# A change to a kernel

A Trainium2 kernel in raw Bass. Each change is traced through the code before it is run; then its result is given, and at the end why.

## The inputs

From the reference program:

~~~python
D_MODEL = 1024
BATCH = 1
SEQ = 256
DEPTH = 1
CHUNK = 64
N_MEM = 256
EPS = 1e-6
SB_HEADS = 8
SB_HEAD_DIM = 64
SB_WIDTH = SB_HEADS * SB_HEAD_DIM
SB_Q_BLOCK = 128
GDN_HEADS = 4
GDN_HEAD_DIM = 128
GDN_WIDTH = GDN_HEADS * GDN_HEAD_DIM
CONV_WIDTH = 4
X_HEADS = 4
X_HEAD_DIM = D_MODEL // X_HEADS
PEER_HEADS = 8
PEER_KEYS = 128
PEER_EXPERTS = PEER_KEYS * PEER_KEYS
PEER_TOPK = 16
PEER_QDIM = 256
PEER_TOKEN_BLOCK = 128
IN_SPLIT_SIZES = (SB_WIDTH, SB_WIDTH, SB_WIDTH, GDN_WIDTH, GDN_WIDTH, GDN_WIDTH, GDN_WIDTH,
                  GDN_HEADS, GDN_HEADS, D_MODEL, D_MODEL)
IN_COLS = 3 * SB_WIDTH + 4 * GDN_WIDTH + 2 * GDN_HEADS + 2 * D_MODEL
DEPTH_2 = 2
D_FF = 2816
NSA_HEADS = 8
NSA_KV_GROUPS = 2
HEAD_DIM = 64
NSA_WIDTH = NSA_HEADS * HEAD_DIM
KV_WIDTH = NSA_KV_GROUPS * HEAD_DIM
CMP_BLOCK = 32
CMP_STRIDE = 16
CMP_HIDDEN = 128
SLC_BLOCK = 64
RATIO = SLC_BLOCK // CMP_STRIDE
SLC_TOP_N = 16
WINDOW = 512
Q_BLOCK = 128
FORCE_BONUS = 1e4
CONV_K = 3
def setup_inputs(seed=0):
    out = dict(first_inputs(seed))
    for name, value in second_inputs(seed + 1).items():
        if name != "x":
            out[name + "_2"] = value
    return out
def setup_inputs(seed=0):
    import zlib
    import numpy as np
    out = dict(_drawn_inputs(seed))
    spreads = {}
    factors = {'g_cross': 3.41,
     'l0_cmp_pe_k_2': 8.0,
     'l1_ffn1_post_g_2': 2.889,
     'l1_w_dec1_2': 8.0,
     'l1_w_dec2_2': 8.0,
     'l1_k_k_2': 2.915,
     'l1_lnx_b_2': 5.228,
     'l1_ffn2_pre_g_2': 3.286,
     'l1_ffn2_post_g_2': 4.484}
    for name, (base, spread) in spreads.items():
        noise = np.random.default_rng([zlib.crc32(name.encode()), seed]).standard_normal(out[name].shape)
        drawn = base * np.exp(spread * noise) if base else spread * noise
        out[name] = __import__('jax').numpy.asarray(drawn.astype(out[name].dtype))
    for name, factor in factors.items():
        out[name] = (out[name] * factor).astype(out[name].dtype)
    return out
~~~

## The kernel

This version passes the check below. Parts that the changes do not touch are left out, as marked.

~~~python
from contextlib import ExitStack
import numpy as np
import concourse.bass as bass
from concourse import mybir
F32 = mybir.dt.float32
F32R = mybir.dt.float32r
U32 = mybir.dt.uint32
ACT = mybir.ActivationFunctionType
ALU = mybir.AluOpType
AX = mybir.AxisListType
P = 128
D = 1024
T = 256
KT = D // P
TB = T // P
EPS = 1e-6
# ... lines 17 to 20 left out
PEER_HEADS, PEER_KEYS, TOPK = 8, 128, 16
EXPERTS = PEER_KEYS * PEER_KEYS
JOBS = PEER_HEADS * 2
D_FF = 2816
FT = D_FF // P
NSA_HEADS, NSA_GROUPS, NSA_DIM = 8, 2, 64
NSA_REP = NSA_HEADS // NSA_GROUPS
# ... lines 28 to 34 left out
LNX_EPS = 640 * EPS
NEG = -1e30
CLAMP = -1e20
RING = 4
# ... lines 39 to 44 stand in the diff
MISC = CONST_ROWS.index("misc")
assert MISC == len(CONST_ROWS) - 1
HEAD_SELECT = 64
# ... lines 48 to 57 left out
COLUMN_AT = {}
# ... lines 59 to 83 left out
    for tb in range(TB):
# ... lines 85 to 88 left out
    for times, at in EPS_AT.items():
# ... lines 90 to 98 left out
        self.bank, self.names = bank, {}
# ... lines 100 to 110 left out
        self.engine, self.semaphore, self.count = engine, semaphore, 0
    def did(self, instruction):
        instruction.then_inc(self.semaphore, 1)
        self.count += 1
    def settle(self):
        self.engine.wait_ge(self.semaphore, self.count)
class Weights:
    def __init__(self, nc, ctx, dram):
        sb = lambda name, slots, dtype: ctx.enter_context(nc.sbuf_tensor(name, [P, slots, CHUNK], dtype))
# ... lines 120 to 161 left out
class Kernel:
# ... lines 163 to 172 left out
        self.ps = ctx.enter_context(nc.psum_tensor("ps", [P, 8, 512], F32))
# ... lines 174 to 184 left out
    def const(self, name):
        return self.consts[:, CONST_ROWS.index(name), :]
    def column(self, name, tile):
        at, _ = COLUMN_AT[name]
        return self.columns[:, at + tile:at + tile + 1]
    def eps(self, times=1):
        return self.const("misc")[:, EPS_AT[times]:EPS_AT[times] + 1]
# ... lines 192 to 205 left out
def load_and_norm(k, mem):
    S, stale = k.stage()
    with ExitStack() as ctx:
        squares, root = k.sbuf(ctx, "squares", KT, T), k.sbuf(ctx, "root", T)
        table_load = k.sbuf(ctx, "table_load", 1)
# ... lines 211 to 255 left out
def keep_warm(k, pe, n, bank):
    for _ in range(n):
        pe.matmul(k.ps[:, bank, 0:T], k.const("identity"), k.consts[:, 0:2, :].rearrange("p a n -> p (a n)"),
                  start=True, stop=True)
class LateBranch:
    def __init__(self, k, v, own):
        self.k, self.v, self.own = k, v, own
# ... lines 263 to 278 left out
def token_chunk(k, pe, moving, n, width):
    tiles, count = k.w.arrived(pe, width), CHUNK // width
    per_output = KT // count
    output, at = n // per_output, n % per_output
    for i in range(count):
        t = count * at + i
        for tb in range(TB):
# ... lines 286 to 290 left out
        last = product(pe, k.ps[:, bank, 0:T], tiles[:, t, :], moving[:, t, :], start=t == 0, stop=t == KT - 1)
    last.then_inc(k.w.used, 1)
def project_residual(k, parts, gain, after, tokens=None, make=None):
    S, stale = k.stage()
    first = k.w.taken + (make.chunks if make else 0)
    base = 4 if make else 0
    with ExitStack() as ctx:
        squares, root = k.sbuf(ctx, "squares", KT, T), k.sbuf(ctx, "root", TB)
        table_load = k.sbuf(ctx, "table_load", 1)
        with k.nc.Block() as block:
# ... lines 301 to 307 left out
            def _(act):
# ... lines 309 to 311 left out
                for i in range(KT):
# ... lines 313 to 315 left out
                    act.activation(squares[:, i, :], k.x[:, i, :], ACT.Square).then_inc(S["squares_ready"], 1)
# ... lines 317 to 374 left out
class NsaHeads:
# ... lines 376 to 381 left out
    SCORES_AHEAD, AHEAD, BEHIND, RING = 3, 2, 2, 8
    def __init__(self, k, ctx, m):
        sb = lambda name, *shape: k.sbuf(ctx, name, *shape)
        self.k, self.m = k, m
        self.first = k.w.taken
        self.squares, self.scale = sb("squares", KT, T), sb("inverse_rms", 2, T)
        self.by_token, self.table_load = sb("inverse_rms_tokens", TB), sb("table_load", 1)
# ... lines 389 to 398 left out
    def at(self, i):
        h, tb = self.items[i]
# ... lines 401 to 416 left out
    def tensor(self, pe, S):
# ... lines 418 to 440 left out
        def compressed(t):
            if t == 0:
                pe.wait_ge(S["gelus"], 2)
# ... lines 444 to 457 left out
        def cmp_scores(j):
            pe.wait_ge(S["copied"], self.ring(self.QUERIES + max(j, 1)) + 1)
            for tb in range(TB):
                for g in range(NSA_GROUPS):
                    half, at = slice(64 * g, 64 * g + 64), 16 * (NSA_REP * tb + j)
# ... lines 463 to 496 left out
        late_parts_tensor(k, pe, front, m["parts"], self.squares, 7)
# ... lines 498 to 507 left out
                last = product(pe, k.ps[:, self.ring(i) % 4, 0:T], tiles[:, t, :], m["parts"][:, t, :], start=t == 0,
                               stop=t == KT - 1)
# ... lines 510 to 538 left out
    def scalar(self, act, S):
        k, m, p, front = self.k, self.m, self.p, Front(S)
        high = m["parts"].high
        def exps(i):
            h, tb, g, j, keys, half, tok = self.at(i)
            act.wait_ge(S["max_ready"], i + 1)
            for b in range(2):
                part = p[:, i % self.RING, T * b:T * b + keys]
# ... lines 547 to 557 left out
        for i in range(NSA_CHUNKS):
# ... lines 559 to 566 left out
            if i in self.HIDDEN:
                kv = self.HIDDEN.index(i)
                act.wait_ge(S["hidden_ready"], kv + 1)
                if kv == 0:
                    act.activation(self.hidden[:, :, :],
                                   k.ps[:, 7, 0:NSA_GROUPS * N_CMP].rearrange("p (g n) -> p g n", n=N_CMP),
                                   ACT.Gelu_apprx_tanh).then_inc(S["gelus"], 1)
                else:
# ... lines 575 to 579 left out
                    last.then_inc(S["gelus"], 1)
# ... lines 581 to 605 left out
    def vector(self, v, S, own):
        k, m, p, top, total, front = self.k, self.m, self.p, self.top, self.total, Front(S)
        pos, TAPS = m["pos"], CMP_STRIDE
        parts = m["parts"]
# ... lines 610 to 628 left out
        def totals(i):
            v.wait_ge(S["exps_ready"], i + 1)
            v.tensor_scalar(total[:, i, :], total[:, i, :], 1e-30, None, ALU.max).then_inc(S["totals"], 1)
        def inverses(i):
            v.wait_ge(S["totals"], i + 1)
            v.reciprocal(total[:, i, :], total[:, i, :]).then_inc(S["inverses"], 1)
        def gated(i):
            h, tb, g, j, keys, half, tok = self.at(i)
            v.wait_ge(S["inverses"], i + 1)
            for b in range(2):
                part = p[:, i % self.RING, T * b:T * b + keys]
# ... lines 640 to 642 left out
        def compressed_shifted():
            v.wait_ge(S["cmp_scores_ready"], self.N)
            for tb in range(TB):
                far = k.const("misc")[:, N_CMP * tb:N_CMP * tb + N_CMP]
                for g in range(NSA_GROUPS):
                    at = NSA_HEADS * tb + NSA_REP * g
# ... lines 649 to 657 left out
            for tb in range(TB):
                at = slice(NSA_HEADS * tb, NSA_HEADS * tb + NSA_HEADS)
# ... lines 660 to 701 left out
        for tb in range(TB):
# ... lines 703 to 766 left out
class RwkvNorm:
# ... lines 768 to 771 left out
        self.k, self.m, self.parts = k, m, parts
        sb = lambda name, *shape: k.sbuf(ctx, name, *shape)
        self.squares, self.spread = sb("head_squares", KT, T), sb("spread", RW_HEADS, RW_DIM)
# ... lines 775 to 801 left out
    def scalar(self, act, S):
        k, m, y, norm = self.k, self.m, self.k.xn, self.norm
        for q in range(4):
            pair = slice(2 * q, 2 * q + 2)
            act.wait_ge(S["centred"], q + 1)
            act.activation(self.squares[:, pair, :], self.bank(q), ACT.Square).then_inc(S["head_squares"], 1)
# ... lines 808 to 856 left out
def project_late(k, gain, parts, make, banks=(0, 1, 2, 3), sum_bank=4):
    S, stale = k.stage()
    first = k.w.taken + make.chunks
    with ExitStack() as ctx:
        squares, root = k.sbuf(ctx, "squares", KT, T), k.sbuf(ctx, "root", T)
        table_load = k.sbuf(ctx, "table_load", 1)
        with k.nc.Block() as block:
# ... lines 864 to 869 left out
            def _(act):
# ... lines 871 to 876 left out
                for i in range(KT):
                    act.wait_ge(k.w.used, first + i + 1)
                    act.activation(squares[:, i, :], k.ps[:, banks[i % 4], 0:T], ACT.Square).then_inc(S["squares_ready"], 1)
# ... lines 880 to 925 left out
def project_in(k, m, mem, mem_parts):
    S, stale = k.stage()
# ... lines 928 to 938 left out
    with k.nc.Block() as block:
# ... lines 940 to 947 left out
        def _(pe):
# ... lines 949 to 952 left out
                    last = product(pe, k.ps[:, bank, 0:T], tiles[:, t, :], m["parts"][:, t, :], start=t == 0,
                                   stop=t == KT - 1)
                    if t == KT - 1:
                        last.then_inc(k.w.used, 1)
            for i in range(3, ALL):
# ... lines 958 to 977 left out
                feature_tiles(k, pe, ring(i) % 4, m["parts"], k.w.arrived(pe))
                if i == SUMS_AFTER:
# ... lines 980 to 983 left out
                    for t in range(KT):
                        pe.matmul(norm_bank(t), k.const("ones"), sq[:, t, :], start=True, stop=True)\
                          .then_inc(S["sums"], 1)
        @block.vector
        def _(v):
# ... lines 989 to 1016 left out
            def normalise(i):
                if i == SUMS_AFTER + 1:
                    for t in range(KT):
                        v.wait_ge(S["sums"], KT if t % 2 == 0 else t + 1)
# ... lines 1021 to 1055 left out
                v.tensor_tensor(m["parts"].low[:, t, :], k.xn[:, t, :], m["parts"].high[:, t, :].bitcast(F32),
                                ALU.subtract).then_inc(S["parts_ready"], 1)
# ... lines 1058 to 1078 left out
        def _(act):
# ... lines 1080 to 1084 left out
            for i in range(COPIED):
# ... lines 1086 to 1090 left out
                if i == MEM_SQUARES:
                    act.wait_ge(k.consts_loaded, 32)
                    for half in range(2):
                        part = slice(4 * half, 4 * half + 4)
                        act.activation(sq[:, part, :], mem[:, part, :], ACT.Square).then_inc(S["mem_squares"], 1)
# ... lines 1096 to 1104 left out
                if i == BA_LAST + 1:
# ... lines 1106 to 1110 left out
                    act.activation(a[:, 2], a[:, 2], ACT.Ln, bias=1.0).then_inc(S["softplus_log"], 1)
            for i in range(COPIED, Z):
                act.wait_ge(k.w.used, first + i + 1)
                act.activation(m["z"][:, i - COPIED, :], k.ps[:, ring(i) % 4, 0:T], ACT.Silu).then_inc(S["activated"], 1)
                k.w.round_high(act, first + i + 1)
            act.wait_ge(S["convolved"], CONV)
            for group in range(3):
                part = y[:, 4 * group:4 * group + 4, :]
                act.activation(part, part, ACT.Silu).then_inc(S["silu"], 1)
            for group in range(2):
                act.wait_ge(S["silu"], group + 1)
                act.activation(sq[:, 4 * group:4 * group + 4, :], y[:, 4 * group:4 * group + 4, :],
                               ACT.Square).then_inc(S["squares"], 1)
            act.wait_ge(S["beta_in"], 1)
            act.activation(m["beta"][:, :, :], m["beta"][:, :, :], ACT.Sigmoid)
            for i in range(Z, ALL):
# ... lines 1127 to 1130 left out
                if i == SUMS_AFTER + 1:
                    act.wait_ge(S["eps_added"], KT)
                    act.activation(sq[:, :, :], sq[:, :, :], ACT.Sqrt).then_inc(S["roots"], 1)
# ... lines 1134 to 1141 left out
def stick_breaking(k, m):
    S, stale = k.stage()
    H, SEG, SKEW = SB_HEADS, 3 * P, 3
    with ExitStack() as ctx:
# ... lines 1146 to 1149 left out
        table_load = k.sbuf(ctx, "table_load", 1)
        def half(h):
            return slice(64 * (h % 2), 64 * (h % 2) + 64)
        with k.nc.Block() as block:
# ... lines 1154 to 1157 left out
            def _(pe):
                def sums(h):
# ... lines 1160 to 1192 left out
            def _(act):
# ... lines 1194 to 1200 left out
                for h in range(H):
                    act.wait_ge(S["exps"], h + 1)
                    act.activation(w[:, h, :], w[:, h, :], ACT.Ln, bias=1.0).then_inc(S["log_ready"], 1)
# ... lines 1204 to 1256 left out
def invert_tensor(k, pe, S, lt, x, u, pc, groups):
    n, size = (LEVELS - 1) * groups, u.shape[2]
    def product_step(i):
        g, level = i % groups, 1 + i // groups
        if i < groups:
            pe.wait_ge(S["inverse_started"], min(i + 3, groups))
        else:
            pe.wait_ge(S["inverse_updated"], i - groups + 1)
# ... lines 1265 to 1275 left out
    for i in range(n):
# ... lines 1277 to 1282 left out
        for h in range(size):
            if level < LEVELS - 1:
                for q, part in enumerate(HALVES):
                    at = slice(64 * h + 32 * q, 64 * h + 32 * q + 32)
                    pe.matmul(k.ps[part, 3 * (i % 2) + 1, at], u[:, g, h, part], block_columns(pc[:, i % 2, h, :], level, 0),
                              start=True, stop=True)
                for q, part in enumerate(HALVES):
                    at = slice(64 * h + 32 * q, 64 * h + 32 * q + 32)
# ... lines 1291 to 1303 left out
    for bank in (1, 4):
# ... lines 1305 to 1312 left out
def invert_vector(k, v, S, x, u, pc, groups, negative=False):
# ... lines 1314 to 1326 left out
    for i in range(n):
# ... lines 1328 to 1331 left out
        if level < LEVELS - 1:
            for odd, (dst, bank) in enumerate(((x, 1), (u, 2))):
                part = level_columns(dst[:, g, :, :], level, odd)
# ... lines 1335 to 1340 left out
def four(ap):
    return ap.rearrange("p (h n) -> p h n", h=4)
def gdn_chunks(k, m):
    S, stale = k.stage()
    H = GDN_HEADS
    q, kk, vv = (lambda h: m["qkv"][:, h, :]), (lambda h: m["qkv"][:, 4 + h, :]), (lambda h: m["qkv"][:, 8 + h, :])
    with ExitStack() as ctx:
        sb = lambda name, *shape: k.sbuf(ctx, name, *shape)
        wide_g, wide_b = sb("wide_g", 2, H, P), sb("wide_beta", 2, H, P)
        sums = sb("gc_columns", 2, H)
# ... lines 1351 to 1353 left out
        tail, bias = sb("exp_to_end_columns", 2, H), sb("not_upto", P)
# ... lines 1355 to 1363 left out
        with k.nc.Block() as block:
# ... lines 1365 to 1433 left out
            def _(act):
# ... lines 1435 to 1447 left out
                act.activation(edge[:, :, :], sums[:, :, :], ACT.Exp).then_inc(S["edges"], 1)
# ... lines 1449 to 1455 left out
                act.activation(grown[:, :, :], four(k.ps[:, 6, :]), ACT.Exp).then_inc(S["grown"], 1)
# ... lines 1457 to 1465 left out
                act.activation(w_t[:, :, :], four(k.ps[:, 2, :]), ACT.Copy).then_inc(S["solution_out"], 1)
                act.wait_ge(S["state_ready"], 1)
                act.activation(state[:, :, :], four(k.ps[:, 4, :]), ACT.Copy).then_inc(S["state_out"], 1)
# ... lines 1469 to 1472 left out
            def _(v):
# ... lines 1474 to 1476 left out
                        v.tensor_scalar(wide_g[:, tb, h, :], k.const("ones"), m["decay"][:, 1, tb, h:h + 1],
                                        None, ALU.mult)
                        last = v.tensor_scalar(wide_b[:, tb, h, :], k.const("ones"),
                                               m["beta"][:, tb, h:h + 1], None, ALU.mult)
# ... lines 1481 to 1496 left out
                v.tensor_copy(sums[:, :, :], both[:, :, 0, :]).then_inc(S["sums_out"], 1)
# ... lines 1498 to 1502 left out
                v.tensor_tensor(tail[:, :, :], tail[:, :, :], sums[:, :, :], ALU.subtract).then_inc(S["sums_out"], 1)
# ... lines 1504 to 1524 left out
                    v.tensor_tensor(m["parts"].low[:, pair, :], m["o_sb"][:, pair, :], m["parts"].high[:, pair, :].bitcast(F32),
                                    ALU.subtract)
# ... lines 1527 to 1529 left out
class MergedBranches:
# ... lines 1531 to 1533 left out
        sb, H = (lambda name, *shape: k.sbuf(ctx, name, *shape)), GDN_HEADS
        self.part, self.squares = sb("gated", 2, 2, T), sb("head_squares", H, T)
        self.norm, self.spread, self.select = sb("norms", 2, T), sb("spread", H, P), sb("select", 2 * H - 1)
        self.table_load = sb("table_load", 1)
# ... lines 1538 to 1542 left out
            return product(pe, k.ps[:, i % 4, T * b:T * b + T], tiles[:, 4 * b + t, :], m["parts"][:, 4 * b + t, :],
                           start=t == 0, stop=t == 3)
# ... lines 1545 to 1576 left out
    def vector(self, v, S, own):
        k, m, o, H, merged, first = self.k, self.m, self.m["o_gdn"], GDN_HEADS, self.merged, self.first
        bank = lambda i: k.ps[:, i % 4, :].rearrange("p (b n) -> p b n", b=2)
# ... lines 1580 to 1596 left out
            v.tensor_tensor(m["parts"].low[:, 4 + h, :], o[:, h, :], m["parts"].high[:, 4 + h, :].bitcast(F32),
                            ALU.subtract).then_inc(S["gated_low"], 1)
# ... lines 1599 to 1615 left out
        for i in range(KT):
# ... lines 1617 to 1619 left out
            v.tensor_tensor(self.part[:, i % 2, :, :], gates[:, :, i, :], bank(i), ALU.mult).then_inc(S["tile_gated"], 1)
# ... lines 1621 to 1627 left out
    def scalar(self, act, S):
        k, m, o, H, first = self.k, self.m, self.m["o_gdn"], GDN_HEADS, self.first
        for q in range(2):
            pair = slice(2 * q, 2 * q + 2)
            act.activation(self.squares[:, pair, :], o[:, pair, :], ACT.Square).then_inc(S["head_squares"], 1)
# ... lines 1633 to 1647 left out
        sb = lambda name, *shape: k.sbuf(ctx, name, *shape)
        m = {"parts": parts, "spare": mem, "w_ba": sb("w_ba", KT, 8), "rows": sb("gdn_rows", 8),
             "beta": sb("beta", TB, 4), "decay": sb("decay", 3, TB, 4),
             "z": sb("z_silu", 4, T), "squares": sb("squares_and_outputs", 8, T),
             "gates": sb("gates", 16, T), "qkv": sb("qkv", 12, T)}
# ... lines 1653 to 1667 left out
class CrossHeads:
    chunks = 3 * KT
    VALUES, QUERIES = KT, 2 * KT
    RING = 3
    def __init__(self, k, ctx, q, kk, v_tok, parts, mem_parts):
        self.k, self.q, self.kk, self.v_tok, self.parts, self.mem_parts = k, q, kk, v_tok, parts, mem_parts
        self.first = k.w.taken
        self.table_load = k.sbuf(ctx, "table_load", 1)
# ... lines 1676 to 1689 left out
    def tensor(self, pe, S):
# ... lines 1691 to 1702 left out
        def transposes(h):
# ... lines 1704 to 1707 left out
            for tb in range(TB):
                pe.wait_ge(S["probs_ready"], TB * h + tb + 1)
                for mb in range(TB):
                    at = T * mb + P * tb
# ... lines 1712 to 1834 left out
class Route:
    def __init__(self, k, ctx):
        H, K = PEER_HEADS, TOPK
        sb = lambda name, *shape, dtype=F32: k.sbuf(ctx, name, *shape, dtype=dtype)
        self.early_scores, self.spare = sb("key_scores", H, TB, PEER_KEYS), sb("key_scores_spare", TB, PEER_KEYS)
        self.late_scores = k.xn[:, :, :].rearrange("p n (b d) -> p n b d", b=TB)
        self.tops, self.tops_at = sb("top", TB, 2 * H, K), sb("top_at", TB, 2 * H, K, dtype=U32)
        self.iota = k.const("misc")[:, 32:48]
        self.sums, self.sums_spare = sb("pair_sums", K * K), sb("pair_sums_spare", K * K)
        self.best, self.best_at = sb("best", K), sb("best_at", K, dtype=U32)
        self.place, self.place_f = sb("best_place", 2, K, dtype=U32), sb("best_place_f", 2, K)
        self.top_n, self.hot = sb("top_numbers", 2, K), sb("one_hot", 2 * K, K)
        self.key, self.total = sb("key_numbers", 2, K), sb("gate_sum", JOBS, 1)
        self.experts, self.gates = sb("experts", JOBS, K, dtype=U32), sb("expert_gates", JOBS, K)
    def scores(self, n):
        return self.early_scores[:, n, :, :] if n < PEER_HEADS else self.late_scores[:, n - PEER_HEADS, :, :]
def peer_experts(k, ctx, parts):
    S, stale = k.stage()
    first = k.w.taken
    N, K = 2 * PEER_HEADS, TOPK
    SLOTS_ALL = JOBS * K
    assert DIAGONALS == N
    FIRST_GATHER = 6
    sb = lambda name, *shape, dtype=F32: k.sbuf(ctx, name, *shape, dtype=dtype)
    route = Route(k, ctx)
    q, keys = sb("peer_q", 2, T), sb("subkeys", N, PEER_KEYS)
    diagonal = keys
    totals = k.xn[:, :, :].rearrange("p n d -> p (n d)").rearrange("p (b d) -> p b d", b=TB)
# ... lines 1863 to 1868 stand in the diff
    with k.nc.Block() as block:
        @block.sync
        def _(sp):
# ... lines 1872 to 1875 left out
        def _(pe):
# ... lines 1877 to 1884 left out
            for n in range(N):
# ... lines 1886 to 1892 left out
                if n == 2:
                    for i in range(4):
                        for t in range(4):
                            last = pe.transpose(k.ps[:, 4 + i, P * t:P * t + P],
                                                k.xn[:, 4 * (i % 2) + t, P * (i // 2):P * (i // 2) + P],
                                                k.const("identity"))
# ... lines 1899 to 1906 stand in the diff
                                            k.const("identity"))
                    last.then_inc(S["features_ready"], 1)
            pe.wait_ge(S["scores_out"], N)
            for i in range(SLOTS_ALL):
                if i == SLOTS_ALL - K + 6:
                    total_to_features(0)
                tb = block_of(i)
                pe.wait_ge(k.v_ready[i % V_RING], 16 * (i // V_RING + 1))
                pe.wait_ge(S["diagonals"], i + 1)
                for half in range(2):
# ... lines 1917 to 1925 stand in the diff
                act.wait_ge(S["shifted"], j + 1)
                act.activation(route.gates[:, j, :], route.gates[:, j, :], ACT.Exp, accum_out=route.total[:, j, :])\
                   .then_inc(S["gate_exps"], 1)
            for n in range(N + 1):
# ... lines 1930 to 1935 left out
                if n:
# ... lines 1937 to 1939 left out
                    for tb in range(TB):
                        last = act.activation(route.scores(n - 1)[:, tb, :], k.ps[:, 2 + (n - 1) % 2, P * tb:P * tb + P],
                                              ACT.Copy, scale=k.token_scale[:, tb:tb + 1])
                    last.then_inc(S["scores_out"], 1)
# ... lines 1944 to 1972 stand in the diff
                index = bass.IndirectOffsetOnAxis(ap=route.experts[:, i // K, i % K:i % K + 1], axis=0)
                if i % K == 0:
                    pool.wait_ge(S["routed"], i // K + 1)
                if i >= U_RING:
                    pool.wait_ge(S["dots"], i - U_RING + 1)
                pool.indirect_dma_start(out=u_rows[:, i % U_RING, :], out_offset=None, in_=k.dram["peer_u"],
                                        in_offset=index).then_inc(k.u_ready[i % U_RING], 16)
                if i >= V_RING:
                    pool.wait_ge(S["quads_used"], (i - V_RING) // QUAD + 1)
# ... lines 1982 to 1987 left out
            for i in range(min(N - FIRST_GATHER, U_RING), SLOTS_ALL):
                gather(i)
        @block.vector
        def _(v):
            own = Steps(v, S["vector_steps"])
            def keys_of(h):
                for n in (2 * h, 2 * h + 1):
                    v.wait_ge(S["scores_out"], n + 1)
                    top16(v, own, lambda tb: route.scores(n)[:, tb, :], lambda tb: route.spare[:, tb, :],
# ... lines 1997 to 2007 left out
            def experts_of(j):
# ... lines 2009 to 2014 left out
                own.did(v.tensor_copy(route.place_f[:, :, :], route.place[:, :, :]))
                own.settle()
                hot, places = route.hot[:, :, :], route.place_f[:, :, :].rearrange("p a i -> p (a i)")
                own.did(v.tensor_tensor(hot, places.unsqueeze(2).broadcast_to([P, 2 * K, K]),
                                        over(route.iota, 2 * K), ALU.is_equal))
                own.settle()
                hot4 = hot.rearrange("p (a i) j -> p a i j", a=2)
                own.did(v.tensor_tensor(hot4, hot4, route.top_n[:, :, :].unsqueeze(2).broadcast_to([P, 2, K, K]),
                                        ALU.mult))
                own.settle()
                own.did(v.tensor_reduce(route.key[:, :, :].rearrange("p a i -> p (a i)"), hot, AX.X, ALU.add))
                own.settle()
                own.did(v.scalar_tensor_tensor(route.key[:, 0, :], route.key[:, 0, :], float(PEER_KEYS),
                                               route.key[:, 1, :], ALU.mult, ALU.add))
                own.settle()
                v.tensor_copy(route.experts[:, j, :], route.key[:, 0, :]).then_inc(S["routed"], 1)
            def gates_of(j):
                v.wait_ge(S["gate_exps"], j + 1)
                own.did(v.reciprocal(route.total[:, j, :], route.total[:, j, :]))
                own.settle()
                v.tensor_scalar(route.gates[:, j, :], route.gates[:, j, :], route.total[:, j, :], None, ALU.mult)\
                 .then_inc(S["gates_ready"], 1)
            def add_features(tb):
# ... lines 2038 to 2044 stand in the diff
                experts_of(j)
            keys_of(1)
            v.wait_ge(S["transposed"], 4)
            for i in range(SLOTS_ALL):
                j, s = i // K, i % K
# ... lines 2050 to 2059 left out
                if i == SLOTS_ALL - 4:
                    add_features(0)
                row = u_rows[:, i % U_RING, :]
                v.wait_ge(k.u_ready[i % U_RING], 16 * (i // U_RING + 1))
                v.tensor_tensor_reduce(out=row, in0=row,
# ... lines 2065 to 2072 stand in the diff
        for t in (2 * q, 2 * q + 1):
            last = pe.matmul(k.ps[:, sum_bank, 0:T], k.const("ones"), squares[:, t, :], start=t == 0, stop=t == KT - 1)
        return last
    for t in range(KT):
        if t in (2, 4, 6):
            sums(t // 2 - 1)
        if t == 6:
            sums(3).then_inc(S["sum_ready"], 1)
        pe.wait_ge(S["parts_ready"], t + 1)
        for bank, tiles in enumerate(first_three):
            last = product(pe, k.ps[:, bank, 0:T], tiles[:, t, :], parts[:, t, :], start=t == 0, stop=t == KT - 1)
            if t == KT - 1:
                last.then_inc(k.w.used, 1)
def late_parts_scalar(k, act, S, src, gain, parts, squares):
    for q in range(4):
# ... lines 2088 to 2090 left out
        act.activation(squares[:, 2 * q:2 * q + 2, :], src[:, 2 * q:2 * q + 2, :], ACT.Square).then_inc(S["squares_ready"], 1)
# ... lines 2092 to 2103 left out
def ffn(k, name, final=None):
    S, stale = k.stage()
# ... lines 2106 to 2109 left out
    with ExitStack() as ctx:
        sb = lambda name, *shape: k.sbuf(ctx, name, *shape)
        x_parts, h_parts = k.pair(ctx, "moving", KT, T), k.pair(ctx, "hidden", 2, T)
        gate, up, hidden = sb("gate", 2, T), sb("up", 2, T), sb("hidden_full", 2, T)
# ... lines 2114 to 2120 stand in the diff
            @block.sync
            def _(sp):
                clear(sp, stale)
                k.w.load_ahead(sp, first, 3 * FT - 1)
            @block.tensor
            def _(pe):
                def ones_sum(bank, tiles, start, stop):
                    for i in range(tiles.shape[1]):
                        last = pe.matmul(k.ps[:, bank, 0:T], k.const("ones"), tiles[:, i, :], start=start and i == 0,
                                         stop=stop and i == tiles.shape[1] - 1)
                    return last
                def down(f):
# ... lines 2133 to 2135 left out
                    for o in range(KT):
                        for n, (w, m) in enumerate(((tiles.high, moving.high), (tiles.high, moving.low),
                                                    (tiles.low, moving.high))):
                            last = pe.matmul(acc[:, o, :], w[:, o, :], m, start=f == n == 0 and o % 2 == 0,
                                             stop=f == FT - 1 and n == 2, skip_group_check=True)
# ... lines 2141 to 2150 stand in the diff
                    for b in range(2):
                        if f > 1 or b:
                            feature_tiles(k, pe, 2 * (f % 2) + b, x_parts, k.w.arrived(pe))
# ... lines 2154 to 2156 left out
                ones_sum(0, squares[:, 6:8, :], True, False)
                pe.wait_ge(S["most_added"], 1)
                ones_sum(0, squares[:, 0:1, :], False, True).then_inc(S["sum_ready"], 1)
                keep_warm(k, pe, 5, 1)
# ... lines 2161 to 2178 stand in the diff
                    act.activation(gate[:, f % 2, :], gate[:, f % 2, :], ACT.Silu).then_inc(S["gate_ready"], 1)
                    if f == FT - 1:
                        act.activation(table_load[:, :], k.const("ones")[:, 0:1], ACT.Sqrt)
                    k.w.round_high(act, up_done(f + 1) if f + 1 < FT else first + 3 * FT - 1)
                for b in range(4):
# ... lines 2184 to 2187 left out
                    act.activation(squares[:, 2 * b:2 * b + 2, :], acc[:, 2 * b:2 * b + 2, :], ACT.Square)\
                       .then_inc(S["squares_ready"], 1)
                if final:
# ... lines 2191 to 2194 left out
                act.activation(scale[:, 0, :], k.ps[:, 0, 0:T], ACT.Sqrt, bias=k.eps(4), scale=4.0 / D)\
                   .then_inc(S["root_ready"], 1)
                for t in (4, 5):
                    act.activation(k.xn[:, t, :], acc[:, t, :], ACT.Copy, scale=k.column(post, t))
            @block.vector
            def _(v):
# ... lines 2201 to 2217 stand in the diff
                own.did(v.reciprocal(scale[:, 1, :], scale[:, 0, :]))
                own.settle()
                for f in range(FT):
# ... lines 2221 to 2243 left out
                    if final and f == 1:
                        v.wait_ge(S["own_root"], 1)
                        v.reciprocal(own_scale[:, 1, :], own_scale[:, 0, :]).then_inc(S["own_scale"], 1)
# ... lines 2247 to 2261 left out
            def _(pool):
                if final:
                    pool.wait_ge(S["own_scale"], 1)
# ... lines 2265 to 2270 left out
        sb = lambda name, *shape: k.sbuf(ctx, name, *shape)
# ... lines 2272 to 2298 left out
        sb = lambda name, *shape: k.sbuf(ctx, name, *shape)
# ... lines 2300 to 2316 left out
def rwkv_project(k, m):
    S, stale = k.stage()
    first = k.w.taken
    RATE = -float(np.exp(-0.5))
    R, K, V, END = 0, KT, 2 * KT, 3 * KT
# ... lines 2322 to 2329 left out
    with ExitStack() as ctx:
        sb = lambda name, *shape: k.sbuf(ctx, name, *shape)
# ... lines 2332 to 2341 left out
        root, scale = hidden[:, 0, :], hidden[:, 1, :]
        norm, inverse_norm = hidden[0:H2, 0, :], hidden[0:H2, 1, :]
        squares = down[0][:, :, :].rearrange("p k n -> p (k n)").rearrange("p (i n) -> p i n", i=2)
# ... lines 2345 to 2354 left out
        with k.nc.Block() as block:
# ... lines 2356 to 2363 left out
            def _(pe):
# ... lines 2365 to 2410 left out
                def values_by_tokens(q):
                    pe.wait_ge(S["bonus_made"], q + 1)
                    for tb in range(TB):
                        for t in (2 * q, 2 * q + 1):
                            at = T * tb + P * (t % 2)
# ... lines 2416 to 2466 left out
            def _(act):
                for i, name in enumerate(("strict", "upto") * 2 + ("level0",) * 4):
                    act.activation(m["quad_mask"][:, i, :], k.const(name), ACT.Copy)
                for q in range(4):
                    act.wait_ge(S["x_ready"], q + 1)
                    act.activation(branch_squares[:, pair(q), :], k.x[:, pair(q), :], ACT.Square).then_inc(S["squares_ready"], 1)
                k.w.round_high(act, first)
                act.wait_ge(S["sum_ready"], 1)
                act.activation(root, k.ps[:, 7, 0:T], ACT.Sqrt, bias=k.eps(), scale=1.0 / D).then_inc(S["root_ready"], 1)
# ... lines 2476 to 2478 left out
                def key_square(t):
# ... lines 2480 to 2482 left out
                    act.activation(squares[:, t % 2, :], kk[:, t, :], ACT.Square).then_inc(S["key_squares"], 1)
                def head_root(half):
                    act.wait_ge(S["norms"], half + 1)
                    act.activation(norm, norm, ACT.Sqrt).then_inc(S["roots"], 1)
# ... lines 2487 to 2500 left out
                for c in range(END):
# ... lines 2502 to 2524 left out
                    if c in (11, 12):
# ... lines 2526 to 2529 left out
                        for t in range(4 * (c - 11), 4 * (c - 11) + 4):
                            act.activation(gate[:, t, :], m["a"][:, t, :], ACT.Identity, scale=k.column("l1_k_a_2", t),
                                           bias=ungated[:, t:t + 1]).then_inc(S["gate_ready"], 1)
# ... lines 2533 to 2552 left out
            def _(v):
# ... lines 2554 to 2579 left out
                def key_raw(t):
                    v.wait_ge(S["copied"], K + t + 1)
# ... lines 2582 to 2586 left out
                            own.did(v.tensor_tensor_scan(run[:, t, b], k.const("ones"), m["sig"][:, t, b], 0.0,
                                                         ALU.mult, ALU.add))
# ... lines 2589 to 2627 left out
                def keys(q):
# ... lines 2629 to 2632 left out
                    part, past = c4(kk[:, pair(q), :]), c4(decay[:, pair(q), :])
# ... lines 2634 to 2750 left out
        sb = lambda name, *shape: k.sbuf(ctx, name, *shape)
# ... lines 2752 to 2758 left out
        for tb in range(TB):
            rwkv_chunk(k, m, tb)
def rwkv_chunk(k, m, tb):
    S, stale = k.stage()
# ... lines 2763 to 2767 left out
    half = lambda h: slice(64 * (h % 2), 64 * (h % 2) + 64)
# ... lines 2769 to 2887 left out
    S, stale = k.stage()
# ... lines 2889 to 2936 left out
def layouts(a):
# ... lines 2938 to 2971 left out
    groups = lambda c: np.concatenate([c[:, :64], c[:, :64], c[:, 64:], c[:, 64:]], axis=1)
# ... lines 2973 to 3005 left out
~~~

## The check

Each version is built for the chip and then run in the instruction-level simulator with its race detector on. The run must end, and the outputs must be finite and agree with the reference within bounds. A version can fail by a data race, a semaphore race, a deadlock, NaN or inf, wrong values, a read of memory that it has not written, or a refusal by the build. The simulator fills memory that was never written with NaN and refuses most reads of bytes that still belong to an earlier tile.

## Change 1, to the kernel above

~~~diff
--- before.py
+++ after.py
@@ -39,6 +39,7 @@
 SPLIT = 4
 CHUNK = 8 * P
 LEVELS = 7
+X_SUM = 5
 U_RING, V_RING, DIAGONALS, QUAD = 6, 14, 16, 4
 CONST_TILES = ["ones", "identity", "head_ones", "upto", "neg_suffix", "neg_ones", "strict", "level0"] + [f"inner{i}" for i in (1, 3, 5)]
 CONST_ROWS = CONST_TILES + ["causal0", "causal1a", "causal1b", "misc"]
@@ -1863,6 +1864,7 @@
     dots = sb("expert_dots", SLOTS_ALL)
     gelus, weights = sb("expert_gelus", SLOTS_ALL), sb("expert_weights", SLOTS_ALL)
     u_rows, v_rows = sb("u_rows", U_RING, D), sb("v_rows", V_RING, D)
+    x_squares = route.early_scores
     block_of = lambda i: (i // K) % TB
     row_of = lambda bank: k.ps[:, bank:bank + 2, :].rearrange("p b n -> p (b n)")
     tokens, sums = [row_of(4 + 2 * tb) for tb in range(TB)], [row_of(2 * tb) for tb in range(TB)]
@@ -1899,8 +1901,8 @@
                         last.then_inc(S["transposed"], 1)
             key_scores(N - 1)
             def total_to_features(tb):
-                pe.wait_ge(S["totals_out"], tb + 1)
                 for half in range(2):
+                    pe.wait_ge(S["totals_out"], 2 * tb + half + 1)
                     for t in range(4):
                         at = P * (4 * half + t)
                         last = pe.transpose(k.ps[:, 4 + 2 * tb + half, P * t:P * t + P], totals[:, tb, at:at + P],
@@ -1917,9 +1919,17 @@
                     last = pe.matmul(k.ps[:, 2 * tb + half, :], diagonal[:, i % DIAGONALS, :],
                                      v_rows[:, i % V_RING, 512 * half:512 * half + 512],
                                      start=i < TB * K and i % K == 0, stop=i >= SLOTS_ALL - TB * K and i % K == K - 1)
+                    if i == SLOTS_ALL - 1 and half == 0:
+                        last.then_inc(S["first_half"], 1)
                 if i % QUAD == QUAD - 1:
                     last.then_inc(S["quads_used"], 1)
             total_to_features(1)
+            for tb in range(TB):
+                for half in range(2):
+                    pe.wait_ge(S["x_squares"], 2 * tb + half + 1)
+                    for t in range(4 * half, 4 * half + 4):
+                        pe.matmul(k.ps[:, X_SUM, P * tb:P * tb + P], k.const("ones"), x_squares[:, t, tb, :],
+                                  start=t == 0, stop=t == KT - 1)
         @block.scalar
         def _(act):
             def gate_exps(j):
@@ -1944,29 +1954,45 @@
                 if n in (8, 11):
                     gate_exps((8, 11).index(n))
             def total_out(tb):
-                act.wait_ge(S["quads_used"], (SLOTS_ALL - K * (TB - 1 - tb)) // QUAD)
-                act.activation(totals[:, tb, :], sums[tb], ACT.Copy).then_inc(S["totals_out"], 1)
-            for i in range(0, SLOTS_ALL, 2):
+                for half in range(2):
+                    if tb == TB - 1 and half == 0:
+                        act.wait_ge(S["first_half"], 1)
+                    else:
+                        act.wait_ge(S["quads_used"], (SLOTS_ALL - K * (TB - 1 - tb)) // QUAD)
+                    at = slice(512 * half, 512 * half + 512)
+                    act.activation(totals[:, tb, at], sums[tb][:, at], ACT.Copy).then_inc(S["totals_out"], 1)
+            def square_x(tb):
+                for half in range(2):
+                    act.wait_ge(S["features_added"], 2 * tb + half + 1)
+                    act.activation(x_squares[:, 4 * half:4 * half + 4, tb, :],
+                                   k.x[:, 4 * half:4 * half + 4, P * tb:P * tb + P], ACT.Square)\
+                       .then_inc(S["x_squares"], 1)
+            groups = [(i, i + 1) for i in range(0, SLOTS_ALL - 2, 2)] + [(SLOTS_ALL - 2,), (SLOTS_ALL - 1,)]
+            for g, group in enumerate(groups):
+                i = group[0]
                 j = i // K
                 if i % K == 2 and 2 <= j + 1 < JOBS:
                     gate_exps(j + 1)
                 if i == SLOTS_ALL - K + 4:
                     total_out(0)
-                act.wait_ge(S["dots"], i + 2)
-                act.activation(gelus[:, i:i + 2], dots[:, i:i + 2], ACT.Gelu,
+                if i == SLOTS_ALL - 1:
+                    square_x(0)
+                act.wait_ge(S["dots"], group[-1] + 1)
+                act.activation(gelus[:, i:group[-1] + 1], dots[:, i:group[-1] + 1], ACT.Gelu,
                                scale=k.token_scale[:, block_of(i):block_of(i) + 1]).then_inc(S["gelus"], 1)
-                act.wait_ge(S["gelus"], i // 2 + 1)
+                act.wait_ge(S["gelus"], g + 1)
                 act.wait_ge(S["gates_ready"], j + 1)
-                for n in (i, i + 1):
+                for n in group:
                     act.activation(weights[:, n:n + 1], gelus[:, n:n + 1], ACT.Copy,
                                    scale=route.gates[:, j, n % K:n % K + 1]).then_inc(S["weights"], 1)
-                for n in (i, i + 1):
+                for n in group:
                     act.wait_ge(S["weights"], n + 1)
                     if n >= DIAGONALS:
                         act.wait_ge(S["quads_used"], (n - DIAGONALS) // QUAD + 1)
                     act.activation(diagonal[:, n % DIAGONALS, :], k.const("identity"), ACT.Copy, scale=weights[:, n:n + 1])\
                        .then_inc(S["diagonals"], 1)
             total_out(1)
+            square_x(1)
         @block.gpsimd
         def _(pool):
             def gather(i):
@@ -2038,7 +2064,8 @@
                 for half in range(2):
                     v.wait_ge(S["features_ready"], 2 * tb + half + 1)
                     part = k.x[:, 4 * half:4 * half + 4, P * tb:P * tb + P]
-                    v.tensor_tensor(part, part, four(k.ps[:, 4 + 2 * tb + half, :]), ALU.add)
+                    v.tensor_tensor(part, part, four(k.ps[:, 4 + 2 * tb + half, :]), ALU.add)\
+                     .then_inc(S["features_added"], 1)
             keys_of(0)
             for j in range(TB):
                 pairs_of(j)
@@ -2065,8 +2092,8 @@
                                        in1=tokens[block_of(i)], scale=1.0, scalar=0.0, op0=ALU.mult, op1=ALU.add,
                                        accum_out=dots[:, i:i + 1]).then_inc(S["dots"], 1)
             add_features(1)
-def late_parts_tensor(k, pe, S, parts, squares, sum_bank):
-    keep_warm(k, pe, 6, 3)
+def late_parts_tensor(k, pe, S, parts, squares, sum_bank, warm=6):
+    keep_warm(k, pe, warm, 3)
     first_three = [k.w.arrived(pe) for _ in range(3)]
     def sums(q):
         pe.wait_ge(S["squares_ready"], q + 1)
@@ -2114,7 +2141,7 @@
         squares, scale = sb("squares", KT, T), sb("inverse_rms", 2, T)
         table_load = sb("table_load", 1)
         if final:
-            x_squares, own_scale = sb("x_squares", KT, T), sb("own_inverse_rms", 2, T)
+            own_scale = sb("own_inverse_rms", 2, T)
         src = k.xn if final else k.x
         acc = k.ps[:, 4:8, :].rearrange("p b (two n) -> p (b two) n", two=2)
         with k.nc.Block() as block:
@@ -2141,10 +2168,7 @@
                         if f == FT - 1 and o in (1, 3, 5):
                             last.then_inc(S["pairs_done"], 1)
                     last.then_inc(k.w.used, 1)
-                late_parts_tensor(k, pe, S, x_parts, squares, 4)
-                if final:
-                    pe.wait_ge(S["x_squares_added"], 1)
-                    ones_sum(5, x_squares[:, 0:2, :], True, True).then_inc(S["x_sum_ready"], 1)
+                late_parts_tensor(k, pe, S, x_parts, squares, 4, warm=2 if final else 6)
                 for f in range(1, FT):
                     if f >= 2:
                         pe.wait_ge(S["hidden_ready"], f - 1)
@@ -2161,18 +2185,17 @@
             @block.scalar
             def _(act):
                 late_parts_scalar(k, act, S, src, pre, x_parts, squares)
-                if final:
-                    act.activation(x_squares[:, :, :], k.x[:, :, :], ACT.Square).then_inc(S["x_squares"], 1)
                 k.w.round_high(act, first)
                 if final:
+                    act.activation(own_scale[:, 0, :], k.ps[:, X_SUM, 0:T], ACT.Sqrt, bias=k.eps(), scale=1.0 / D)\
+                       .then_inc(S["own_root"], 1)
                     act.wait_ge(S["mean_ready"], 1)
                     act.activation(scale[:, 0, :], scale[:, 1, :], ACT.Sqrt).then_inc(S["root_ready"], 1)
-                    act.activation(own_scale[:, 0, :], k.ps[:, 5, 0:T], ACT.Sqrt, bias=k.eps(), scale=1.0 / D)\
-                       .then_inc(S["own_root"], 1)
                 else:
                     act.wait_ge(S["sum_ready"], 1)
                     act.activation(scale[:, 0, :], k.ps[:, 4, 0:T], ACT.Sqrt, bias=k.eps(), scale=1.0 / D)\
                        .then_inc(S["root_ready"], 1)
+                act.activation(table_load[:, :], k.const("ones")[:, 0:1], ACT.Silu)
                 k.w.round_high(act, first + 1)
                 for f in range(FT):
                     act.wait_ge(S["gate_scaled"], f + 1)
@@ -2201,17 +2224,11 @@
                 own = Steps(v, S["vector_steps"])
                 late_parts_vector(k, v, S, src, pre, x_parts, FinalGain(k, v, final) if final else LateBranch(k, v, own))
                 if final:
-                    v.wait_ge(S["x_squares"], 1)
-                    own.did(v.tensor_tensor(x_squares[:, 0:4, :], x_squares[:, 0:4, :], x_squares[:, 4:8, :], ALU.add))
-                    own.settle()
-                    v.tensor_tensor(x_squares[:, 0:2, :], x_squares[:, 0:2, :], x_squares[:, 2:4, :], ALU.add)\
-                     .then_inc(S["x_squares_added"], 1)
+                    own.did(v.tensor_scalar(scale[:, 0, :], k.ps[:, X_SUM, 0:T], EPS / D, EPS * EPS, ALU.mult, ALU.add))
                 k.w.split_low(v, first)
                 if final:
+                    own.settle()
                     v.wait_ge(S["sum_ready"], 1)
-                    v.wait_ge(S["x_sum_ready"], 1)
-                    own.did(v.tensor_scalar(scale[:, 0, :], k.ps[:, 5, 0:T], EPS / D, EPS * EPS, ALU.mult, ALU.add))
-                    own.settle()
                     v.scalar_tensor_tensor(scale[:, 1, :], k.ps[:, 4, 0:T], 1.0 / D, scale[:, 0, :], ALU.mult, ALU.add)\
                      .then_inc(S["mean_ready"], 1)
                 v.wait_ge(S["root_ready"], 1)
~~~

### Trace

1. The diff, in its order.
   - `X_SUM = 5` names a PSUM bank.
   - `x_squares = route.early_scores` aliases a [128, 8, 2, 128] buffer.
   - `total_to_features` waits on `totals_out` once per half.
   - The last slot's half 0 matmul increments `first_half`.
   - After `total_to_features(1)`, TensorE sums `x_squares` into bank 5, columns 0:128 and 128:256.
   - `total_out` is split in halves, `square_x` is new, and the last pair of slots becomes two groups of one.
   - `add_features` increments `features_added`.
   - `late_parts_tensor` gets `warm`.
   - `ffn` loses its own `x_squares`, `x_squares_added` and `x_sum_ready`. VectorE and ScalarE now read bank 5 directly, and a Silu into `table_load` is added.

2. `totals_out` counts. `total_out(0)` gives 1 and 2, `total_out(1)` gives 3 and 4. TensorE waits for `2 * tb + half + 1`, which is 1, 2, 3, 4. Each half reads `totals[:, tb, at:at + P]` with `at` in 0..511 or 512..1023, the part just written. The counts agree.

3. `first_half`. `sums[1]` is banks 2 and 3. At i = 255, half 0 writes bank 2 and half 1 writes bank 3. ScalarE reads bank 2 after `first_half` is 1, while TensorE writes bank 3. The second half waits for `quads_used` (256 - 0)//4 = 64, the increment of matmul 255 half 1. Different banks, so nothing collides.

4. Groups. There are 127 pairs (starts 0 to 252), then (254,) and (255,). `gelus` gains one per group, and the wait `g + 1` is 1 at g = 0, 64 at g = 63 (i = 126) and 129 at g = 128. `dots` waits are 2, 128, 255, 256. The start 244 for `total_out(0)` is even and present. `i % K == 2` falls only on pair starts. Weights and diagonals still run n = 0..255.

5. Can the new `square_x(0)` at i = 255 deadlock? It needs `features_added` 2. VectorE runs `add_features(0)` at i = 252, which needs `features_ready` 2 from TensorE at i = 246. TensorE there needs `totals_out` 2, issued by ScalarE at 244 after `quads_used` 60, meaning matmul 239. None of these needs slot 255. Group 254 needs `dots` 255, which VectorE issues after `add_features(0)`. The chain is acyclic. At the tail, `total_out(1)` precedes `total_to_features(1)`, then `add_features(1)`, `square_x(1)` and the final sums.

6. The alias. `early_scores` is last used by the VectorE key selection for n < 8, issued before the slot loop's end. `square_x` writes after a VectorE increment from a later instruction on the same engine, which the Trainium skill describes as a strict FIFO. Shapes: out [128, 4, 128], in [128, 4, 128]. The matmul reads `x_squares[:, t, tb, :]`, [128, 128], after `x_squares` reaches `2 * tb + half + 1`. Halves 0 and 1 cover t = 0..3 and 4..7, so each byte is written before its read.

7. Could the first sum into bank 5 overtake VectorE's read of bank 5 in `add_features(0)`, half 1? ScalarE's wait `features_added >= 1`, in front of the first `x_squares` increment, alone covers only half 0, in bank 4. TensorE has, however, already passed `totals_out >= 3`. ScalarE issues that copy after `square_x(0)`, which held its queue until `features_added >= 2`. So the read of bank 5 is over. The reads of `add_features(1)` are in banks 6 and 7. This suspicion closes.

8. Accumulation in bank 5. For tb = 0, t = 0 starts and t = 7 stops; then tb = 1 starts at columns 128:256. The second start clears written-bits over the bank but not data, and the first group is already complete. Values in 0:128 survive.

9. `ffn` and bank 5. TensorE uses bank 3 for warming, 0 to 2 for the first tiles and 4 for the sum; `acc` covers 4 to 7 only in `down`, after gated hidden tiles that follow both reads. The sums come from the preceding stage. The main sequence and the code at a block's end are left out, so nothing is presumed against them.

10. The two reads of bank 5 in `ffn`. VectorE, after `late_parts_vector`: `own.did(v.tensor_scalar(scale[:, 0, :], k.ps[:, X_SUM, 0:T], ...))`. ScalarE, after `k.w.round_high(act, first)`: `act.activation(own_scale[:, 0, :], k.ps[:, X_SUM, 0:T], ACT.Sqrt, ...)`. Both cover partitions 0..127 and columns 0..255 of one bank. Does anything order them? Before the change, ScalarE first did `act.wait_ge(S["mean_ready"], 1)`, and `mean_ready` followed VectorE's settled read. Now the ScalarE read stands in front of that wait. `k.w.split_low(v, first)` may follow the rounding, but VectorE's read is issued before it and ScalarE's read after the rounding. VectorE's next wait that could cover the ScalarE read is `root_ready`, after both reads. No printed line orders the pair in either direction.

11. Does a pair of reads matter? The Trainium skill's PSUM page states that ScalarE and VectorE reading one bank and quadrant together raise a collision, reads against reads included, and that colliding reads mostly return wrong data. The reads fall close together: each stands just after its engine's late parts and around the first weight chunk. Some of `late_parts_scalar` and `late_parts_vector` is left out, but those parts come before both reads and would have to put one engine's later read behind the other's; no printed line does.

12. Remaining places. `scale[:, 0, :]` is written by VectorE, settled, read, then overwritten by ScalarE after `mean_ready`. `own_scale` is read by VectorE after `own_root`. Between the Silu and the later Sqrt into `table_load`, ScalarE waits for `gate_scaled`, which VectorE raises for f >= 1 only after it has waited for `gate_ready`, an increment behind that Silu. PSUM reads are legal for both engines. These close.

13. Weighing. The counts, the alias and the late sums hold; the riskiest of them, bank 5 against `add_features(0)`, is closed by ScalarE's wait for `features_added` 2 before `total_out(1)`. What stays open is step 10: the wait on `mean_ready` no longer separates two engines on bank 5. If the check treats read against read as a bank conflict, as the chip does, that is the first failure; if it only looks at pairs with a write, the version would pass. The forecast is a PSUM bank conflict, with real doubt.

Verdict before the run: it fails with a data race (chance of passing: 46 in 100).

### Result

The version failed with a data race.

~~~text
PsumBankConflict: PSUM bank conflict (core 0): DVE READ(ps) and the earlier Activation READ(ps) both use PSUM bank 5, partitions 0-31, and nothing orders them: the earlier instruction is Activation instruction #1052 and engine DVE is only synchronized with Activation instructions through #1050.
Prior Instruction I-13778 : ACT Activation out=[dt.float32@own_inverse_rms_106_set:[[512, 128], [1, 256]]] in=[dt.float32@ps_set+2560:[[4096, 128], [1, 256]], dt.float32@consts_1_set+1840:[[1920, 128], [1, 1]], 0.0009765625, 0] func=ActivationFunctionType.Sqrt  update:S[stage1_8]++1
Current Instruction I-14063 : DVE TensorScalarPtr out=[dt.float32@inverse_rms_104_set:[[512, 128], [1, 256]]] in=[dt.float32@ps_set+2560:[[4096, 128], [1, 256]], 0.0000000009765625, 0.000000000001] op0=AluOpType.mult reverse0=False op1=AluOpType.add reverse1=False apply_transpose=False is_tensor_scalar_addr=False is_scalar_tensor_tensor=False is_tensor_tensor_scan=False negate_second_output=False  update:S[stage1_14]++1
~~~

## Trying a fix

Step 10 found this fault. The message's DVE read into `inverse_rms` and its Activation read #1052 into `own_inverse_rms` share bank 5; DVE is synchronized only through #1050. A wait by VectorE on `own_root` before its read supplies the missing order without a new semaphore.

~~~diff
--- before.py
+++ after.py
@@ -2225,4 +2225,5 @@
                 late_parts_vector(k, v, S, src, pre, x_parts, FinalGain(k, v, final) if final else LateBranch(k, v, own))
                 if final:
+                    v.wait_ge(S["own_root"], 1)
                     own.did(v.tensor_scalar(scale[:, 0, :], k.ps[:, X_SUM, 0:T], EPS / D, EPS * EPS, ALU.mult, ALU.add))
                 k.w.split_low(v, first)
~~~

The ScalarE read increments `own_root` on completion, so VectorE's read now follows it. ScalarE reaches that read before it waits for `mean_ready`, and its rounding of chunk `first` comes before VectorE's `split_low`, so no cycle appears. The later wait on `own_root` at f == 1 still needs 1. A left-out dependency or a fault later in the final stage is the remaining risk, and it looks small. Chance of passing: 88 in 100.

The patched version passed the check.

The pass confirms that a wait on `own_root` before VectorE's read supplies the missing order; the patched version was not run on a chip. The patch cures the fault and keeps the whole change. VectorE's read can no longer run ahead of the ScalarE read. The forecast's "rounding of chunk `first` comes before VectorE's `split_low`" rests on left-out lines.

## Why change 1 failed

The rule that decides the case is on the PSUM page: two engines on one bank and quadrant must be kept apart, reads included. Before the change, `act.wait_ge(S["mean_ready"], 1)` protected these lines.

A chip would be exposed too: the page's measurements of ScalarE reads beside VectorE reads gave `PSUM_COLLISION` and mostly wrong data. Whether these two overlap in time on a chip was not run.

The trace in hindsight. The forecast was right. Steps 10 and 11 decided it. The message settles step 13's doubt, "if it only looks at pairs with a write, the version would pass": the checker reported READ against READ.

Step 10's "VectorE's next wait that could cover the ScalarE read is `root_ready`" holds: the `v.wait_ge(S["sum_ready"], 1)` in front of it is a TensorE signal, and TensorE sends it having waited only for ScalarE increments issued before the ScalarE read.

Steps 6 and 9 leaned on left-out lines, for the last use of `early_scores` and for the stages between. The patched version's pass shows no fault there. Step 11 leaned on the unprinted rest of `late_parts_scalar` and `late_parts_vector`; the message confirms that they give no order.

To carry over. When a change moves one engine's PSUM read ahead of a semaphore wait, check whether that wait was what ordered it against another engine's access to the same bank and quadrant, counting a read against a read as a conflict.
